# A change to a kernel

A Trainium2 kernel in raw Bass for eight cores. Each change is traced through the code before it is run; then its result is given, and at the end why.

## The inputs

From the reference program:

~~~python
D_MODEL = 1024
BATCH = 32
SEQ = 2048
DEPTH = 1
MIX_WIDTH = D_MODEL
POOL_WIDTH = MIX_WIDTH // 2
POOL_WINDOWS = (2, 4, 8, 16)
POOL_GROUPS = len(POOL_WINDOWS)
POOL_CH = POOL_WIDTH // POOL_GROUPS
SGU_WIDTH = MIX_WIDTH - POOL_WIDTH
SGU_HEADS = 4
SGU_HD = SGU_WIDTH // SGU_HEADS
CHUNK = 128
IN_COLS = POOL_WIDTH + 2 * SGU_WIDTH
D_FF = int(math.ceil((8 * D_MODEL / 3) / 256) * 256)
LN_EPS = 1e-5
DEEPNORM_ALPHA = float((2.0 * DEPTH) ** 0.25)
DEEPNORM_BETA = float((8.0 * DEPTH) ** -0.25)
kernel_name = "hybrid_pool_sgu_deepnorm_layer"
def setup_inputs(seed: int = 0) -> dict:
    key = jax.random.key(seed)
    ks = jax.random.split(key, 16)
    f32 = jnp.float32
    def nrm(k, shape, scale):
        return jax.random.normal(k, shape, f32) * scale
    return {
        "x": jax.random.normal(ks[0], (BATCH, SEQ, D_MODEL), f32),
        "w_in": nrm(ks[1], (DEPTH, D_MODEL, IN_COLS), D_MODEL ** -0.5),
        "pool_w": nrm(ks[2], (DEPTH, POOL_GROUPS, POOL_CH, POOL_CH), POOL_CH ** -0.5),
        "pool_scale": 1.0 + nrm(ks[3], (DEPTH, POOL_WIDTH), 0.1),
        "sgu_ln_g": 1.0 + nrm(ks[4], (DEPTH, SGU_WIDTH), 0.01),
        "sgu_ln_b": nrm(ks[5], (DEPTH, SGU_WIDTH), 0.01),
        "sgu_w": nrm(ks[6], (DEPTH, SGU_HEADS, CHUNK, CHUNK), CHUNK ** -0.5),
        "sgu_b": 1.0 + nrm(ks[7], (DEPTH, SGU_HEADS, CHUNK), 0.01),
        "w_out": nrm(ks[8], (DEPTH, MIX_WIDTH, D_MODEL), MIX_WIDTH ** -0.5 * DEEPNORM_BETA),
        "ln1_g": 1.0 + nrm(ks[9], (DEPTH, D_MODEL), 0.01),
        "ln1_b": nrm(ks[10], (DEPTH, D_MODEL), 0.01),
        "w_gate_up": nrm(ks[11], (DEPTH, D_MODEL, 2 * D_FF), D_MODEL ** -0.5),
        "w_down": nrm(ks[12], (DEPTH, D_FF, D_MODEL), D_FF ** -0.5 * DEEPNORM_BETA),
        "ln2_g": 1.0 + nrm(ks[13], (DEPTH, D_MODEL), 0.01),
        "ln2_b": nrm(ks[14], (DEPTH, D_MODEL), 0.01),
    }
~~~

## The kernel

This version passes the check below. Parts that the changes do not touch are left out, as marked.

~~~python
import numpy as np
from contextlib import ExitStack
import concourse.bass as bass
import concourse.mybir as mybir
from concourse.bass_utils import run_bass_kernel_spmd
F32 = mybir.dt.float32
F16 = mybir.dt.float16
AF = mybir.ActivationFunctionType
ALU = mybir.AluOpType
N_CORES = 8
D = 1024
SEQ = 2048
TOK = 4 * SEQ
T = 1024
NT = TOK // T
DFF = 2816
NJ = DFF // 128
NH = NJ // 2
ALPHA = float(2.0 ** 0.25)
EPS = 1e-5
WINDOWS = (2, 4, 8, 16)
class Once:
    def __init__(self, engine):
        self.engine = engine
        self.seen = {}
    def wait_ge(self, sem, value):
        if self.seen.get(sem.name, 0) < value:
            self.seen[sem.name] = value
            self.engine.wait_ge(sem, value)
SEMAPHORES = (
    "pv pp pu pg pgu pdn po pset "
    "av ap au as1 as2 as4 al1 al2 aq az afold "
    "dws dpw dBsg dbs dba dzv dsc dyl dcw dM dg1 dg2 ds1 da2 dm2 da1 dm1 dT dsum ddn das dnm1 dnm2 "
    "dx1 dy1 dx2 dy2 do dA "
    "qset qhalo qpad qv1 qv2 qa1 qb1 qc1 qa2 qb2 qpr "
    "tr0 tr1 tsmall tsb twoutp twouts tnorm "
    "tx00 tx01 tx1 tw0 tw1 tw2 tw3 tw4 tw5 tsin tsout"
).split()
GATE_HEAD = ((1, 0), (2, 0), (1, 1), (1, 2), (2, 1), (6, 0), (6, 1), (5, 0), (7, 0), (3, 0), (4, 0), (2, 2),
             (5, 1), (7, 1), (6, 2), (3, 1), (4, 1))
GATE_STEP = ((1, 0), (5, 1), (2, 0), (7, 1), (6, 0), (3, 1), (4, 1))
GATE_UP = GATE_HEAD + tuple((p, c - d) for c in range(3, NJ + 1) for p, d in GATE_STEP if c - d < NJ)
GATE_UP_AT = {x: i + 1 for i, x in enumerate(GATE_UP)}
N_GU = len(GATE_UP)
GU_BLOCK = {1: 0, 2: 1, 6: 2, 5: 3, 7: 4, 4: 5, 3: 6}
GU_SIDE = {1: "B11", 2: "B21", 6: "T2", 5: "T1", 7: "T3", 4: "T4", 3: "B22"}
GU_SUM = {5: 1, 7: 2, 6: 3, 3: 4}
HB = {"B11": 0, "B21": 1, "T3": 2, "B22": 3, "T1": 4, "T2": 5, "T4": 6}
XB = (5, 6, 7, 4)
YB = (0, 1, 2, 3)
PLAIN_BANKS = (5, 6, 7, 4, 0, 1, 2, 3)
KPARTS = ((0, 4), (4, 8), (8, 11))
KSPLIT = ((0, 2), (2, 4), (4, 6), (6, 8), (8, 10), (10, 11))
COVER = {0: (0, 1), 1: (1, 2, 3), 2: (3, 4, 5), 3: (5, 6)}
ENDS_ON = {0: 20, 1: 21, 2: 21, 3: 21, 4: 18, 5: 19, 6: 19}
IN_ORDER = (0, 1, 4, 5, 2, 3)
LAST = tuple(("dn", NT - 2, i) for i in range(9)) + tuple(("out", NT - 1, i) for i in range(4)) + tuple(
    ("dn", NT - 2, i) for i in range(9, 21))
LAST_SLOT = (4, 5, 6, 0, 1, 2, 3, 4, 5, 6, 0, 1, 2, 3, 0, 4, 5, 6, 1, 2, 3, 0, 4, 5, 6)
PREP_BUF = (0, 1, 2, 0, 1, 2, 0, 1, 0, 1, 0)
PREP_AT = (3, 5, 7, 9, 11, 13, 15, 17, 19)
def n_prep(q, k):
    return PREP_BUF[:k].count(q)
def n_gu(t, name, j):
    return t * N_GU + GATE_UP_AT[(name, j)]
def n_dn(t, phase, i):
    return (phase * 8 + i + 1) if t == 0 else 96 + 28 * (t - 1) + phase * 4 + i + 1
def n_plain(chunk):
    return 16 * ((1 if chunk % 6 == 5 else 2) + (2 if chunk >= 7 else 0))
def n_dd(t, i):
    return i + 1 if t == 0 else 16 + 28 * (t - 1) + i + 1
def n_q2(t, i):
    return 2 * t + i // 4 + 1 if t + 1 < NT or i < 4 else 2 * t + i - 2
def n_sq1(t, b):
    return 16 * t + b + 1 - (8 if t == NT - 1 else 0)
def n_sq2(t, i):
    return 16 * t + 9 + i + (8 if t == NT - 2 else 0)
def out_at(t, i):
    return (i // 8, i % 8) if t == NT - 1 else ((i // 4) % 2, i // 8 * 4 + i % 4)
def out_bank(t, i):
    return i % 4 if t == NT - 1 else i % 8
def row_slot(t, b):
    return b if b >= 4 or t % 2 == 0 else 8 + b
def chunk_table():
    at, had = {}, [0] * 7
    def put(key, slot):
        had[slot] += 1
        at[key] = (slot, had[slot])
    for t in range(NT):
        if t == NT - 2:
            for key, slot in zip(LAST, LAST_SLOT):
                put(key, slot)
            continue
        n = 21 if t else 12
        if t:
            for i in range(21):
                put(("dn", t, i), (4 + i) % 7)
        if t + 1 < NT:
            for i in range(4):
                put(("out", t + 1, i), (4 + n + i) % 7)
# ... lines 101 to 104 left out
CHUNK = chunk_table()
def build_nc():
    nc = bass.Bass("TRN2", target_bir_lowering=False)
    def din(name, shape):
        return nc.dram_tensor(name, list(shape), F32, kind="ExternalInput").ap()
# ... lines 110 to 127 left out
    w_gu_d = din("w_gate_up", [NJ, 128, 2048])
    w_dn_d = din("w_down", [NH, 128, 4, 512])
    cw_d = din("c_cw", [128, 4, 16])
    out_d = nc.dram_tensor("out", [TOK, D], F32, kind="ExternalOutput").ap()
    scr_gu = nc.dram_tensor("scr_gu", [NJ, 128, 3584], F16, kind="Internal").ap()
    scr_dn = nc.dram_tensor("scr_dn", [7, 128, NH * 512], F16, kind="Internal").ap()
    scr_in = nc.dram_tensor("scr_in", [6, 128, 2048], F16, kind="Internal").ap()
    scr_out = nc.dram_tensor("scr_out", [4, 128, 2048], F16, kind="Internal").ap()
    with ExitStack() as es:
        def sb(name, shape, dt):
            return es.enter_context(nc.sbuf_tensor("sb_" + name, list(shape), dt))
        aR = sb("a", [128, 2 * NJ * 512], F16)
        hT = sb("hT", [128, 7 * 2048], F16)
        H = sb("h", [128, 12, D], F32)
        M = sb("mix", [128, 8, T], F16)
        XS = sb("xs", [128, 8192], F16)
# ... lines 144 to 161 left out
        ps = es.enter_context(nc.psum_tensor("ps", [128, 8, 512], F32))
        S = {n: es.enter_context(nc.semaphore("s_" + n)) for n in SEMAPHORES}
        def several(name, n):
            return [es.enter_context(nc.semaphore(f"s_{name}{i}")) for i in range(n)]
# ... lines 166 to 172 left out
        def fv(region, byte_lo, n):
            return region[:, byte_lo // 2: byte_lo // 2 + 2 * n].bitcast(F32)
        def hv(region, byte_lo, n):
            return region[:, byte_lo // 2: byte_lo // 2 + n]
        def rw(s, lo=0, hi=2048):
            return ring[:, s * 2048 + lo: s * 2048 + hi]
        def rk4(s):
            return rw(s).rearrange("p (k c) -> p k c", k=4)
        def rk8(s):
            return rw(s).rearrange("p (k c) -> p k c", k=8)
# ... lines 183 to 186 left out
        A_HALF = NJ * 1024
        A11, A12, A21, A22 = 0, NH * 1024, A_HALF, A_HALF + NH * 1024
        E1 = 16384
        XP_O, XP_W, Y_O = 12288, 1280, 8192
        U_O, Z_O = A_HALF + 14336, A_HALF + 6144
# ... lines 192 to 199 left out
        def zrow(t, b):
            return hv(M2, b * 2048, D) if t == NT - 1 else z16[b]
        def hrow(t, b):
            return fv(XS, (b - 4) * 4096, D) if t == NT - 1 and b >= 4 else H[:, row_slot(t, b), :]
        def hTv(n, k0=0, k1=4):
            return hT[:, HB[n] * 2048 + k0 * 512: HB[n] * 2048 + k1 * 512]
        def h_side(n):
            return hTv(n).rearrange("p (k t) -> p k t", k=4)
# ... lines 208 to 212 left out
        def col(r, c):
            return st[:, r, c:c + 1]
        def cols(r0, n, c):
            return st[:, r0:r0 + n, c:c + 1]
        def row1(t, b):
            return (t % 2) * 8 + b
# ... lines 219 to 223 left out
        TMP = [tmp(t) for t in range(NT)]
        def a1v(j):
            return hv(aR, j * 1024, 512)
        def a2v(j):
            return hv(aR, A_HALF + j * 1024, 512)
# ... lines 229 to 233 left out
        def mixh(h, half):
            return M[:, 4 + h, half * 512:half * 512 + 512]
        def pe_program(e):
# ... lines 237 to 243 left out
            def in_slot(t, i):
                return 1 + i if t < 2 else CHUNK[("in", t, i)][0]
# ... lines 246 to 295 left out
            def in_stage(t):
                v_stage(t)
                p_stage(t)
                if t == 0:
                    for c in range(2):
                        u_stage(0, c, (2 * c, 2 * c + 1), [("ap", 2 * c + 1 + h) for h in range(2)])
                    setup()
                    u_stage(0, 2, (4, 5), (("afold", 8), ("afold", 1)))
                    u_stage(0, 3, (6, 7), (("afold", 2), ("afold", 3)))
                    return
                for c in range(4):
                    u_stage(t, c, (2 * c, 2 * c + 1), [("ap", 8 * t + 2 * c + 1 + h) for h in range(2)])
# ... lines 308 to 336 left out
            def out_stage(t):
                w.wait_ge(S["dM"], 4 * t + 4)
                for i in range(16):
                    dh, b = out_at(t, i)
                    w.wait_ge(S["dg2"], 8 * t + 4 * (b // 4) + 4)
                    if t == 0:
                        wv = [fold[:, dh * 2048:(dh + 1) * 2048], wouts[:, dh * 2048:(dh + 1) * 2048]]
                        w.wait_ge(S["afold"], 4 * dh + 4)
                        w.wait_ge(S["twouts"], 16)
                    else:
                        wv = []
                        for kh in range(2):
                            s, n = CHUNK[("out", t, dh * 2 + kh)]
                            w.wait_ge(t_chunk[s], 16 * n)
                            wv.append(rw(s))
                    if t == NT - 1 and i >= 4:
                        w.wait_ge(S["do"], 16 * t + i - 3)
                    elif t == NT - 1:
                        w.wait_ge(S["ddn"], n_dd(t - 1, 4 + i))
                    elif i >= 8:
                        w.wait_ge(S["do"], 16 * t + i - 7)
                    elif t == 0:
                        w.wait_ge(S["dg1"], i + 1)
                    elif t == 1:
                        w.wait_ge(S["ddn"], n_dd(0, 8 + (4, 5, 6, 7, 3, 0, 1, 2)[i]))
                    elif i < 4:
                        w.wait_ge(S["ddn"], n_dd(t - 1, 20 + i))
                    else:
                        w.wait_ge(S["ddn"], n_dd(t - 1, 24 + (3, 0, 1, 2)[i - 4]))
                    group(out_bank(t, i), [(M[:, k, b * 128:(b + 1) * 128], wv[k // 4][:, (k % 4) * 512:(k % 4) * 512 + 512])
                                  for k in range(8)]).then_inc(S["po"], 1)
# ... lines 368 to 419 left out
            def gate_up(t):
                k = 0
                for n, (name, j) in enumerate(GATE_UP):
                    product(t, name, j)
                    c = j if name in (1, 2, 6) else j + 1
                    if n >= len(GATE_HEAD) and name in (2, 3) and t + 1 < NT and k < 8:
                        bank = 5 + (7 - k) % 3
                        if k >= 3:
                            w.wait_ge(S["dg1"], 8 * (t + 1) + k - 2)
                        else:
                            w.wait_ge(S["au"], 8 * (t + 2))
                        gate(t + 1, k, bank)
                        k += 1
                    if c == NJ and t:
                        down(t, n - (N_GU - 4))
                    elif c == NJ:
                        plain_down(n - (N_GU - 4))
            def plain_down(n):
                chunk, b = n // 8, n % 8
                dh, k0 = chunk // 6, (chunk % 6) * 2
                k1 = min(k0 + 2, NH)
                s = (4 + chunk) % 7
                bank = PLAIN_BANKS[b]
                w.wait_ge(t_plain[s], n_plain(chunk))
                w.wait_ge(S["dm1" if b < 4 else "dm2"], k1 + NH)
                if chunk == 0:
                    if b < 3:
# ... lines 447 to 456 left out
                for k in range(k0, k1):
                    for x in range(2):
                        f = k + NH * (x if dh == 0 else 1 - x)
                        o = (b // 4) * A_HALF + f * 1024 + (b % 4) * 256
                        pairs.append((hv(aR, o, 128), rv[:, k - k0, x, :]))
                group(bank, pairs, k0 == 0, k1 == NH).then_inc(S["pdn"], 1)
            def down(t, n):
                phase, i = (0, n % 4) if n < 12 else ((n - 8) // 4, n % 4)
                k0, k1 = KPARTS[n // 4] if n < 12 else (0, NH)
                base = t - 1
                bank = (XB if phase in (0, 2, 4, 6) else YB)[i]
                for c in range(k0 // 4, (k1 + 3) // 4):
                    s, had = CHUNK[("dn", t, 3 * phase + c)]
                    w.wait_ge(t_chunk[s], 16 * had)
                if phase == 0:
                    src = hv(aR, A11, NH * 512)
                    w.wait_ge(S["dm1"], NJ * t + k1)
                    if k0 == 0 and i < 3:
                        w.wait_ge(S["dg1"], 8 * min(t + 2, NT))
                    elif k0 == 0:
                        w.wait_ge(S["ds1"], NJ * (t + 1))
                elif phase == 1:
                    src = hv(aR, A12, NH * 512)
                    w.wait_ge(S["dm1"], NJ * (t + 1))
                    w.wait_ge(S["al2"], NJ * (t + 1))
                    w.wait_ge(S["da1"], NJ * (t + 1))
                elif phase == 2:
                    src = hv(aR, A11, NH * 512)
                    w.wait_ge(S["das"], 24 * base + 18)
                    w.wait_ge(S["ddn"], n_dd(t, i))
                elif phase == 3:
                    src = hv(aR, A21, NH * 512)
                    if t + 2 == NT:
                        w.wait_ge(S["do"], 16 * (t + 1) + 13 + i)
                    else:
                        w.wait_ge(S["ddn"], n_dd(t, 4 + i))
                elif phase == 4:
                    src = hv(hT, E1, NH * 512)
                    w.wait_ge(S["ddn"], n_dd(t, 8 + i))
                elif phase == 5:
                    src = hv(aR, A22, NH * 512)
                    w.wait_ge(S["dm2"], NJ * (t + 1))
                    w.wait_ge(S["ddn"], n_dd(t, 12 + i))
                else:
                    src = hv(aR, A12, NH * 512)
                    w.wait_ge(S["das"], 24 * base + 24)
                    w.wait_ge(S["ddn"], n_dd(t, 16 + i))
                pairs = []
                for k in range(k0, k1):
                    s = CHUNK[("dn", t, 3 * phase + k // 4)][0]
                    pairs.append((src[:, k * 512 + i * 128: k * 512 + i * 128 + 128], rk4(s)[:, k % 4, :]))
                ins = group(bank, pairs, k0 == 0 and phase in (0, 1, 3), k1 == NH)
                if k1 == NH:
                    ins.then_inc(S["pdn"], 1)
            in_stage(0)
# ... lines 512 to 596 left out
            def gate_up(t):
                copy1(t, 0)
                copy1(t, 1)
                silu1(t, 0)
                silu1(t, 1)
                copy2(t, 0)
                copy2(t, 1)
                copy4(t, 0)
                copy1(t, 2)
                silu2(t, 0)
                silu1(t, 2)
                copy4(t, 1)
                copy2(t, 2)
                silu2(t, 1)
                for c in range(3, NJ + 1):
                    if c < NJ:
                        copy1(t, c)
                    copy4(t, c - 1)
                    if c < NJ:
                        silu1(t, c)
                        copy2(t, c)
                    silu2(t, c - 1)
                    if t == NT - 1 and c < 7:
                        square2(t - 1, c + 1)
            def in_stage(t):
                p = t - 1
                for b in range(8):
                    gelu_v(t, b)
                    if t and b >= 3:
                        normalise(p, b)
                for q in range(8):
                    copy_p(t, q)
                if t == 0:
                    for q in range(4):
                        gelu_u(0, q, q)
                    for i in range(8):
                        w.wait_ge(S["pset"], i + 2)
                        w.wait_ge(S["dzv"], 8)
                        e.activation(out=fold[:, i * 512:(i + 1) * 512], in_=ps[:, (5 + i) % 8, :],
                                     func=AF.Copy).then_inc(S["afold"], 1)
                    for q in range(4, 8):
                        gelu_u(0, q, q)
                    return
                for q in range(8):
                    gelu_u(t, q, q)
            def out_stage(t):
                if t:
                    for i in range(4, 8):
                        square2(t - 1, i)
                for b in range(4):
                    square1(t, b)
                for b in range(3):
                    normalise(t, b)
                for b in range(4, 8):
                    square1(t, b)
# ... lines 652 to 672 left out
        def dve_program(e):
            w = Once(e)
            def tt(out, in0, in1, op):
                return e.tensor_tensor(out=out, in0=in0, in1=in1, op=op)
# ... lines 677 to 692 left out
            def v_normal(t, b):
                w.wait_ge(S["qv2"], 4 * t + b // 2 + 1)
                e.tensor_scalar(out=zv[:, b, :], in0=gv[b % 4], scalar1=stv[:, b, 6:7], scalar2=stv[:, b, 9:10],
                                op0=ALU.subtract, op1=ALU.mult).then_inc(S["dzv"], 1)
            def pool_scan(t, g):
                odd, win = t % 2, WINDOWS[g]
                w.wait_ge(S["ap"], 8 * t + 2 * g + 2)
                w.wait_ge(S["qpad"], 4 * t + g + 1)
                w.wait_ge(S["dM"], 4 * t + g)
                if odd:
                    w.wait_ge(S["dyl"], 4 * (t // 2) + g + 1)
                e.tensor_tensor_scan(out=yv, data0=xp[:, g, 16:1040], data1=xp[:, g, 16 - win:1040 - win],
                                     initial=ylast[:, g:g + 1] if odd else 0.0, op0=ALU.add,
                                     op1=ALU.subtract).then_inc(S["dsc"], 1)
                w.wait_ge(S["dsc"], 4 * t + g + 1)
                if not odd:
                    e.tensor_copy(out=ylast[:, g:g + 1], in_=yv[:, T - 1:T]).then_inc(S["dyl"], 1)
                    w.wait_ge(S["tsmall"], 16 * 9)
                    tt(yv[:, 0:16], yv[:, 0:16], cw[:, g, :], ALU.mult).then_inc(S["dcw"], 1)
            def pool_mix(t, g):
                if t % 2 == 0:
                    w.wait_ge(S["dcw"], 4 * (t // 2) + g + 1)
                e.scalar_tensor_tensor(out=M[:, g, :], in0=xp[:, g, 16:1040], scalar=-float(WINDOWS[g]), in1=yv,
                                       op0=ALU.mult, op1=ALU.add).then_inc(S["dM"], 1)
# ... lines 717 to 734 left out
            def mean2(t, i):
                b = (4, 5, 6, 7, 0, 1, 2, 3)[i]
                if t == 0:
                    w.wait_ge(S["ddn"], 16)
                elif b >= 4:
                    w.wait_ge(S["ddn"], n_dd(t, 20 + b - 4))
                else:
                    w.wait_ge(S["ddn"], n_dd(t, 24 + b))
                e.tensor_scalar(out=col(16 + b, 2), in0=col(16 + b, 0), scalar1=col(16 + b, 1), scalar2=-1.0 / D,
                                op0=ALU.add, op1=ALU.mult).then_inc(S["dnm2"], 1)
# ... lines 745 to 756 left out
            def gain2(t, i):
                b = (4, 5, 6, 7, 0, 1, 2, 3)[i]
                hb = hrow(t, b)
                w.wait_ge(S["tnorm"], 16 * 4)
                w.wait_ge(S["aq"], n_sq2(t, i))
                e.scalar_tensor_tensor(out=hb, in0=hb, scalar=col(16 + b, 2), in1=g2B[:], op0=ALU.add,
                                       op1=ALU.mult).then_inc(S["dx2"], 1)
            def shift2(t, i):
                b = (4, 5, 6, 7, 0, 1, 2, 3)[i]
                hb = hrow(t, b)
                w.wait_ge(S["tnorm"], 16 * 4)
                w.wait_ge(S["qb2"], n_q2(t, i))
                w.wait_ge(S["dx2"], 8 * t + i + 1)
                e.scalar_tensor_tensor(out=hb, in0=hb, scalar=col(16 + b, 5), in1=b2B[:], op0=ALU.mult,
                                       op1=ALU.add).then_inc(S["dy2"], 1)
            def out_row(t, i):
# ... lines 773 to 778 left out
                e.scalar_tensor_tensor(out=hh, in0=hh, scalar=ALPHA, in1=ps[:, out_bank(t, i), :], op0=ALU.mult, op1=ALU.add,
                                       accum_out=st[:, rr, dh:dh + 1]).then_inc(S["do"], 1)
            def affine(t, half):
                w.wait_ge(S["tsmall"], 16 * 9)
                w.wait_ge(S["tr%d" % half], 64 * (t + 1))
                for k in range(8):
                    v = hTv((("B11", "T3"), ("B21", "B22"))[k // 4][half], k % 4, k % 4 + 1)
                    e.tensor_scalar(out=v, in0=v, scalar1=g1T[:, k:k + 1], scalar2=b1T[:, k:k + 1], op0=ALU.mult,
                                    op1=ALU.add).then_inc(S["dA"], 1)
            def operand_sums(t, lo, hi):
                for n in range(lo, hi):
                    out, in0, in1, a, needs = (("T1", "T3", "B11", 0, 0), ("T2", "B22", "T1", 0, 1),
                                               ("T1", "T3", "B11", 2, 0), ("T2", "B22", "T1", 2, 3),
                                               ("T3", "B22", "T3", 0, 1), ("T4", "B21", "T2", 0, 2),
                                               ("T3", "B22", "T3", 2, 3), ("T4", "B21", "T2", 2, 4))[n]
                    w.wait_ge(S["dA"], 16 * t + 16)
                    if needs:
                        w.wait_ge(S["dT"], 8 * t + needs)
                    tt(hTv(out, a, a + 2), hTv(in0, a, a + 2), hTv(in1, a, a + 2),
                       ALU.subtract).then_inc(S["dT"], 1)
# ... lines 799 to 802 left out
                tt(gblk(j, 3), gblk(j, 6), gblk(j, 5), ALU.add).then_inc(S["dsum"], 1)
                tt(gblk(j, 4), gblk(j, 0), gblk(j, 6), ALU.subtract).then_inc(S["dsum"], 1)
                w.wait_ge(S["dsum"], n + 1)
                tt(gblk(j, 2), gblk(j, 3), gblk(j, 0), ALU.subtract).then_inc(S["dsum"], 1)
                w.wait_ge(S["dsum"], n + 3)
                tt(gblk(j, 6), gblk(j, 1), gblk(j, 2), ALU.subtract).then_inc(S["dsum"], 1)
            def add1(t, j):
                w.wait_ge(S["as1"], NJ * t + j + 1)
                w.wait_ge(S["pgu"], n_gu(t, 2, j))
                tt(TMP[t][0][j % 2], ps[:, 4, :], TMP[t][0][j % 2], ALU.add).then_inc(S["ds1"], 1)
            def add2(t, j):
                w.wait_ge(S["as4"], NJ * t + j + 1)
                w.wait_ge(S["pgu"], n_gu(t, 7, j))
                tt(a2v(j), ps[:, 3, :], TMP[t][2][j % 2], ALU.add).then_inc(S["da2"], 1)
            def times2(t, j):
                w.wait_ge(S["da2"], NJ * t + j + 1)
                w.wait_ge(S["al2"], NJ * t + j + 1)
                tt(a2v(j), a2v(j), TMP[t][4][j % 2], ALU.mult).then_inc(S["dm2"], 1)
            def add_and_times1(t, j):
                w.wait_ge(S["as2"], NJ * t + j + 1)
                w.wait_ge(S["pgu"], n_gu(t, 4, j))
                if j == 0 and t + 1 < NT:
                    w.wait_ge(S["qhalo"], 4 * ((t + 1) // 2 + 1))
                if t == 1 and j == 15:
                    w.wait_ge(t_preps[2], 16 * n_prep(2, NH))
                tt(a1v(j), ps[:, 3, :], TMP[t][1][j % 2], ALU.add).then_inc(S["da1"], 1)
                w.wait_ge(S["da1"], NJ * t + j + 1)
                w.wait_ge(S["al1"], NJ * t + j + 1)
                tt(a1v(j), a1v(j), TMP[t][3][j % 2], ALU.mult).then_inc(S["dm1"], 1)
            def aside(t, c, part):
                if t == 0 and part == 0 and 3 <= c < NJ - 1:
                    weight_sums(c + 1)
                if t + 1 < NT and 3 <= c < 7:
                    gate(t + 1, 2 * (c - 3) + part, 5 + (7 - 2 * (c - 3) - part) % 3)
                elif t + 1 == NT and part == 0 and 3 <= c < 15:
                    if c < 7:
                        shift2(t - 1, c - 3)
                    else:
                        (gain2 if c < 11 else shift2)(t - 1, 4 + (c - 7) % 4)
                elif t > 1 and part == 0 and 7 <= c < 11:
                    shift2(t - 1, c - 3)
                elif part and t and 7 <= c < 23:
                    (gain1 if (c - 7) % 2 == 0 else shift1)(t, (c - 7) // 2)
            def gate_up(t):
                if t == 0:
                    weight_sums(0)
                    weight_sums(1)
                add1(t, 0)
                add1(t, 1)
                if t == 0:
                    weight_sums(2)
                add2(t, 0)
                times2(t, 0)
                add_and_times1(t, 0)
                add1(t, 2)
                add2(t, 1)
                if t == 0:
                    weight_sums(3)
                times2(t, 1)
                add_and_times1(t, 1)
                for c in range(3, NJ + 1):
                    aside(t, c, 0)
                    if c < NJ:
                        add1(t, c)
                    add2(t, c - 1)
                    aside(t, c, 1)
                    times2(t, c - 1)
                    add_and_times1(t, c - 1)
            def down_row(t, phase, i):
                b, dh, first, last, bank = ((i, 0, 1, 0, XB), (i, 0, 0, 1, YB), (4 + i, 0, 1, 0, XB), (4 + i, 1, 1, 0, YB),
                                            (4 + i, 1, 0, 1, XB), (4 + i, 0, 0, 1, YB), (i, 1, 1, 1, XB))[phase]
                hh = hrow(t, b)[:, dh * 512:(dh + 1) * 512]
                w.wait_ge(S["dy1"], 8 * t + b + 1)
                w.wait_ge(S["pdn"], n_dn(t, phase, i))
                if not first:
                    w.wait_ge(S["ddn"], n_dd(t, 4 * (phase - 1) + i if phase < 5 else 8 + i))
                ins = e.scalar_tensor_tensor(out=hh, in0=hh, scalar=ALPHA if first else 1.0, in1=ps[:, bank[i], :],
                                             op0=ALU.mult, op1=ALU.add,
                                             **({"accum_out": st[:, 16 + b, dh:dh + 1]} if last else {}))
                ins.then_inc(S["ddn"], 1)
# ... lines 883 to 891 left out
                def v(region, o):
                    return hv(region, o + f0 * 1024, (f1 - f0) * 512)
# ... lines 894 to 910 left out
            def down(t):
# ... lines 912 to 919 left out
                        mean2(0, i)
                    for i in range(4):
                        gain2(0, i)
                    return
                for which in range(2):
                    for n in range(6):
                        act_sum(t, which, n)
                for i in range(4):
                    down_row(t, 0, i)
                for n in range(3):
                    act_sum(t, 2, n)
                down_row(t, 1, 0)
                for n in range(3, 6):
                    act_sum(t, 2, n)
                for i in range(1, 4):
                    down_row(t, 1, i)
                for i in range(4):
                    act_sum(t, 3, i)
                    down_row(t, 2, i)
                if t == NT - 2:
                    for n in range(4, 6):
                        act_sum(t, 3, n)
                    for i in range(16):
                        out_row(t + 1, i)
                        if i >= 8:
                            mean1(t + 1, i - 8)
                    for i in range(4):
                        down_row(t, 3, i)
                else:
                    for i in range(2):
                        act_sum(t, 3, 4 + i)
                        down_row(t, 3, i)
                    for i in range(2, 4):
                        down_row(t, 3, i)
                for phase in range(4, 6):
                    for i in range(4):
                        down_row(t, phase, i)
                        if phase == 5:
                            mean2(t, i)
                for i in range(4):
                    gain2(t, i)
                    down_row(t, 6, i)
                if t == NT - 2:
                    for i in range(4, 8):
                        mean2(t, i)
                    for half in range(2):
                        affine(t + 1, half)
                    operand_sums(t + 1, 0, 8)
            def out_stage(t):
                if t:
                    for i in range(4, 8):
                        mean2(t - 1, i)
                for i in range(16):
                    out_row(t, i)
                    if t and i < 4:
                        shift2(t - 1, i)
                    elif t and i in (5, 7, 9, 11):
                        gain2(t - 1, 4 + (i - 5) // 2)
                    if i >= 12:
                        mean1(t, i - 8)
                    elif 4 <= i < 8:
                        mean1(t, i - 4)
            def in_stage(t):
                for b in range(8):
                    v_stats(t, b)
                    if b % 2 == 1 and b > 1:
                        v_normal(t, b - 3)
                        v_normal(t, b - 2)
                    if t == 2 and b in (5, 7):
                        shift2(0, 4 + (b - 5) // 2)
                v_normal(t, 6)
                v_normal(t, 7)
                for i in range(6, 8):
                    if t == 2:
                        shift2(0, i)
                for g in range(4):
                    if t and g < 2:
                        affine(t - 1, g)
                        if g:
                            operand_sums(t - 1, 0, 8)
                    pool_scan(t, g)
                    pool_mix(t, g)
                    if t == 0 and g == 0:
                        setup_early()
                    if t == 0 and g == 1:
                        setup_bias()
            in_stage(0)
            for k in range(8):
                gate(0, k, k)
            out_stage(0)
            in_stage(1)
            for t in range(NT):
                gate_up(t)
                down(t)
                if t + 1 == NT:
                    for i in range(4):
                        shift2(t, i)
                    for i in range(4, 8):
                        mean2(t, i)
                    for i in range(4, 8):
                        gain2(t, i)
                        shift2(t, i)
                    break
                if t + 2 < NT:
                    out_stage(t + 1)
                    in_stage(t + 2)
        def pool_program(e):
            w = Once(e)
            e.memset(nhalf[:], -0.5).then_inc(S["qset"], 1)
            def v_rstd(t, p):
                def c(i):
                    return stv[:, 2 * p:2 * p + 2, i:i + 1]
                w.wait_ge(S["dba"], 8 * t + 2 * p + 2)
                e.tensor_scalar(out=c(8), in0=c(7), scalar1=1.0, scalar2=EPS, op0=ALU.mult,
                                op1=ALU.add).then_inc(S["qv1"], 1)
# ... lines 1035 to 1049 left out
            def norm2(t, i, n):
                r = 16 + (4, 5, 6, 7, 0, 1, 2, 3)[i]
                done = n_q2(t, i + n - 1)
                w.wait_ge(S["aq"], n_sq2(t, i + n - 1))
                e.tensor_scalar(out=cols(r, n, 4), in0=cols(r, n, 3), scalar1=1.0 / D, scalar2=EPS, op0=ALU.mult,
                                op1=ALU.add).then_inc(S["qa2"], 1)
                w.wait_ge(S["qa2"], done)
                e.tensor_tensor(out=cols(r, n, 5), in0=cols(r, n, 4),
                                in1=nhalf[:, 0:n].rearrange("p (n o) -> p n o", o=1), op=ALU.pow).then_inc(S["qb2"], 1)
            def pads(t, g):
                w.wait_ge(S["pp"], 8 * t + 2 * g + 1)
                if t % 2:
                    w.wait_ge(S["qhalo"], 4 * (t // 2) + g + 1)
                    e.tensor_copy(out=xp[:, g, 0:16], in_=halo[:, g, :]).then_inc(S["qpad"], 1)
                else:
                    e.memset(xp[:, g, 0:16], 0.0).then_inc(S["qpad"], 1)
                    w.wait_ge(S["ap"], 8 * t + 2 * g + 2)
                    e.tensor_copy(out=halo[:, g, :], in_=xp[:, g, 1024:1040]).then_inc(S["qhalo"], 1)
            def in_stage(t):
                for p in range(4):
                    v_rstd(t, p)
                for g in range(4):
                    pads(t, g)
            def load_x(t, half):
                if t > 1:
                    if t == 2:
                        w.wait_ge(S["pdn"], 8 * (4 + 4 * half) + 1)
                    else:
                        w.wait_ge(S["pdn"], n_dn(t - 2, 2 + 2 * half, 0))
                    w.wait_ge(S["dm1"], NJ * (t - 1))
                    w.wait_ge(S["dm2"], NJ * (t - 1))
                else:
                    w.wait_ge(S["pu"], 8)
                e.dma_start(out=XS[:, half * 4096:(half + 1) * 4096], in_=xT_d[t, half]).then_inc(t_x[half], 16)
            def load_prep(k):
                q = PREP_BUF[k]
                if k < 2:
                    w.wait_ge(t_store[2 * q], 16)
                    w.wait_ge(t_store[2 * q + 1], 16)
                elif k == 2:
                    w.wait_ge(S["dM"], 4 * 3)
                else:
                    w.wait_ge(t_preps[q], 16 * n_prep(q, k))
                e.dma_start(out=prep_v(q, 0, 4), in_=w_dn_d[k].rearrange("p b c -> p (b c)")).then_inc(t_prep[q], 16)
            def sums_prep(k):
                q = PREP_BUF[k]
                w.wait_ge(t_prep[q], 16 * n_prep(q, k + 1))
                for o, (out, in0, in1) in enumerate(((4, 3, 0), (5, 2, 4), (3, 2, 3), (6, 1, 5))):
                    if o:
                        w.wait_ge(S["qpr"], 4 * k + o)
                    e.tensor_tensor(out=prep_v(q, out), in0=prep_v(q, in0), in1=prep_v(q, in1),
                                    op=ALU.subtract).then_inc(S["qpr"], 1)
            e.dma_start(out=rw(1), in_=w_in_d[0]).then_inc(S["tw0"], 16)
            e.dma_start(out=XS[:, 0:2048], in_=xT_d[0, 0, :, 0:2048]).then_inc(S["tx00"], 16)
            e.dma_start(out=rw(2), in_=w_in_d[1]).then_inc(S["tw1"], 16)
            e.dma_start(out=XS[:, 2048:4096], in_=xT_d[0, 0, :, 2048:4096]).then_inc(S["tx01"], 16)
            w.wait_ge(S["tw0"], 16)
            e.dma_start(out=XS[:, 4096:8192], in_=xT_d[0, 1]).then_inc(S["tx1"], 16)
            e.dma_start(out=rw(3), in_=w_in_d[4]).then_inc(S["tw4"], 16)
            w.wait_ge(S["tw1"], 16)
            e.dma_start(out=rw(4), in_=w_in_d[5]).then_inc(S["tw5"], 16)
            w.wait_ge(S["tx00"], 16)
            w.wait_ge(S["tx01"], 16)
            e.dma_start(out=rw(5), in_=w_in_d[2]).then_inc(S["tw2"], 16)
            e.dma_start(out=rw(6), in_=w_in_d[3]).then_inc(S["tw3"], 16)
            e.dma_start(out=sb16, in_=sbB_d).then_inc(S["tsb"], 16)
            e.dma_start(out=woutp.rearrange("p (g c) -> p g c", g=4), in_=w_outp_d).then_inc(S["twoutp"], 16)
            w.wait_ge(S["pv"], 1)
            e.dma_start(out=wouts.rearrange("p (d h c) -> p d h c", d=2, h=4), in_=w_outs_d).then_inc(S["twouts"], 16)
            in_stage(0)
            load_x(1, 0)
            load_x(1, 1)
            norm1(0, 0)
            norm1(0, 1)
            in_stage(1)
            for j in range(NJ):
                s = j % 4
                if j >= 4:
                    w.wait_ge(S["pgu"], n_gu(0, 4, j - 4))
# ... lines 1129 to 1138 left out
            for chunk in range(12):
                dh, k0 = chunk // 6, (chunk % 6) * 2
                k1 = min(k0 + 2, NH)
                s = (4 + chunk) % 7
                if chunk < 7:
                    w.wait_ge(S["pgu"], n_gu(0, 4, ENDS_ON[s]))
                    if s == 5:
                        w.wait_ge(S["pgu"], n_gu(0, 4, 18))
                    for u in range(4):
                        if s in COVER[u]:
                            for q in range(2):
                                w.wait_ge(t_gus[u][q], 16 * (6 if u < 2 else 5))
                else:
                    w.wait_ge(S["pdn"], 8 * (chunk - 7) + 8)
                rv = rw(s, 0, (k1 - k0) * 1024).rearrange("p (k b c) -> p k b c", k=k1 - k0, b=2)
                for k in range(k0, k1):
                    e.dma_start(out=rv[:, k - k0, :, :], in_=w_dn_d[k, :, 2 * dh:2 * dh + 2, :]).then_inc(t_plain[s], 16)
                if chunk == 11:
                    load_x(2, 0)
                    load_x(2, 1)
            for t in range(NT):
                if t:
                    if t + 2 < NT:
                        load_x(t + 2, 0)
                        load_x(t + 2, 1)
                if t == NT - 2:
                    norm1(t + 1, 0)
                    norm1(t + 1, 1)
                norm2(t, 0, 4)
                if t + 1 == NT:
                    for i in range(4, 8):
                        norm2(t, i, 1)
                    break
                norm2(t, 4, 4)
                if t + 2 < NT:
                    norm1(t + 1, 0)
                    norm1(t + 1, 1)
                if t + 2 < NT:
                    in_stage(t + 2)
                if t == 0:
                    for k in range(3):
                        load_prep(k)
                    for k in range(NH):
                        sums_prep(k)
                        if k < 5:
                            load_prep(k + 3)
                        elif 6 <= k < NH - 2:
                            load_prep(k + 2)
        def sp_program(e):
            w = Once(e)
            def transposes(t):
                for b in range(8):
                    w.wait_ge(S["az"], 8 * t + b + 1)
                    o = HB["B11" if b < 4 else "T3"] * 2048
                    v = hT[:, o:o + 4096].rearrange("p (k t) -> p k t", k=8)
                    e.dma_start_transpose(out=v[:, :, (b % 4) * 128:(b % 4) * 128 + 128],
                                          in_=zrow(t, b)).then_inc(S["tr%d" % (b // 4)], 16)
            def load_rows(t, b):
                s = row_slot(t, b)
                if t == 0:
                    w.wait_ge(S["pp"], b + 1)
                elif t == NT - 1 and b >= 4:
                    w.wait_ge(S["dm1"], NJ * t)
                    w.wait_ge(S["dm2"], NJ * t)
                elif b >= 4:
                    w.wait_ge(t_store[s], 16 * t)
                elif t == 1:
                    w.wait_ge(S["po"], 16)
                    w.wait_ge(S["tsout"], 16 * 4)
                else:
                    w.wait_ge(t_store[s], 16 * (t // 2))
                    if t == 2:
                        w.wait_ge(t_preps[0], 16 * n_prep(0, NH))
                        w.wait_ge(t_preps[1], 16 * n_prep(1, NH))
                r0 = t * T + b * 128
                e.dma_start(out=hrow(t, b), in_=x_d[r0:r0 + 128, :]).then_inc(t_row[s], 16)
            def store_rows(t, i):
                b = (4, 5, 6, 7, 0, 1, 2, 3)[i]
                s, r0 = row_slot(t, b), t * T + b * 128
                w.wait_ge(S["dy2"], 8 * t + i + 1)
                e.dma_start(out=out_d[r0:r0 + 128, :], in_=hrow(t, b)).then_inc(t_store[s], 16)
            def load_gate_up(t, j):
                s = j % 4
                if j >= 4:
                    w.wait_ge(S["pgu"], n_gu(t, 4, j - 4))
                elif t + 1 == NT:
                    w.wait_ge(S["pdn"], n_dn(t - 1, 5 if s < 2 else 6, 3))
# ... lines 1226 to 1235 left out
            def store_gate_up(j):
                s = j % 4
                for q, i, n in ((0, 0, 3), (1, 3, 4)):
                    w.wait_ge(S["dsum"], j * 4 + 3 + q)
                    e.dma_start(out=scr_gu[j, :, i * 512:(i + n) * 512], in_=gblk(j, i, n)).then_inc(t_gus[s][q], 16)
            def store_prep(k):
                q = PREP_BUF[k]
                w.wait_ge(S["qpr"], 4 * k + 4)
                e.dma_start(out=scr_dn[:, :, k * 512:(k + 1) * 512].rearrange("i p c -> p i c"),
                            in_=prep_v(q, 0, 7).rearrange("p (i c) -> p i c", i=7)).then_inc(t_preps[q], 16)
            def released(key):
# ... lines 1247 to 1250 left out
                else:
                    w.wait_ge(S["po"], 16 * t + 8 * (n // 2) + 8)
            def load_down(t, n):
                s = CHUNK[("dn", t, n)][0]
                phase, c = n // 3, n % 3
                if t == NT - 2 and n >= 7:
                    released(("dn", t, n))
                elif n < 7:
                    w.wait_ge(S["pgu"], n_gu(t, 4, ENDS_ON[s]))
                else:
                    w.wait_ge(S["pdn"], n_dn(t, (n - 7) // 3, 3))
                k0, k1 = KPARTS[c]
                if t == 1:
                    for q in range(3):
                        w.wait_ge(t_preps[q], 16 * n_prep(q, k1))
                e.dma_start(out=rw(s, 0, (k1 - k0) * 512),
                            in_=scr_dn[(0, 1, 5, 3, 4, 6, 2)[phase], :, k0 * 512:k1 * 512]).then_inc(t_chunk[s], 16)
            def load_out(t, n):
                s = CHUNK[("out", t, n)][0]
# ... lines 1270 to 1279 left out
                if n >= 3:
                    w.wait_ge(S["po"], 16 * (t - 1) + (12, 12, 16)[n - 3])
                elif t == 2:
                    w.wait_ge(S["pdn"], 8 * (9 + n) + 8)
                else:
                    w.wait_ge(S["pdn"], n_dn(t - 2, 6, 3))
                w.wait_ge(S["tsin"], 16 * 6)
                e.dma_start(out=rw(s), in_=scr_in[IN_ORDER[n]]).then_inc(t_chunk[s], 16)
            w.wait_ge(S["tw0"], 16)
            for dst, src in ((sgT[:], sgT_d), (scaleT[:], scaleT_d), (cw[:], cw_d), (g1T[:], g1T_d), (b1T[:], b1T_d),
                             (sguw32.rearrange("p (h t) -> p h t", h=4), sguwT_d),
                             (mask32.rearrange("p (h t) -> p h t", h=4), maskT_d),
                             (bs32.rearrange("p (h t) -> p h t", h=4), bsB_d),
                             (pw32.rearrange("p (g c) -> p g c", g=4), poolwT_d)):
                e.dma_start(out=dst, in_=src).then_inc(S["tsmall"], 16)
            for b in range(8):
                load_rows(0, b)
            for i, c in ((4, 2), (6, 3), (8, 0), (10, 1), (12, 4), (14, 5)):
                w.wait_ge(S["po"], i + 1)
                if i == 10:
                    for n in range(2):
                        w.wait_ge(S["afold"], 4)
                        e.dma_start(out=scr_out[n], in_=(fold, wouts)[n][:, 0:2048]).then_inc(S["tsout"], 16)
                e.dma_start(out=scr_in[c], in_=rw(1 + IN_ORDER.index(c))).then_inc(S["tsin"], 16)
            w.wait_ge(S["afold"], 8)
            for n in range(2, 4):
                e.dma_start(out=scr_out[n], in_=(fold, wouts)[n % 2][:, 2048:4096]).then_inc(S["tsout"], 16)
            w.wait_ge(S["pv"], 10)
            for dst, src in ((g1B, g1B_d), (b1B, b1B_d), (g2B, g2B_d), (b2B, b2B_d)):
                e.dma_start(out=dst[:], in_=src).then_inc(S["tnorm"], 16)
            transposes(0)
            for t in range(NT):
                for j in range(NJ):
                    if t:
                        load_gate_up(t, j)
                    if t == 0:
                        store_gate_up(j)
                    if t == 0 and 8 <= j < 12:
                        load_rows(1, j - 8)
                    elif 1 < t < NT - 1 and 15 <= j < 19:
                        load_rows(t + 1, j - 15)
                    if t + 1 == NT and (7 <= j < 11 or 14 <= j < 18):
                        store_rows(t - 1, j - 7 if j < 11 else j - 10)
                    elif t > 1 and t + 1 < NT and 11 <= j < 15:
                        store_rows(t - 1, j - 7)
                    elif t == 1 and j < 4:
                        store_rows(0, 4 + j)
                    if t == 1:
                        for k in range(9):
                            if PREP_AT[k] == j:
                                store_prep(k)
                if t == 1:
                    store_prep(9)
                    load_down(1, 0)
                    load_down(1, 1)
                    store_prep(10)
                    for n in range(2, 4):
                        load_down(1, n)
                    for b in range(4):
                        load_rows(2, b)
                if t == NT - 2:
                    for n, (name, u, chunk) in enumerate(LAST):
                        if n == 7:
                            for b in range(4, 8):
                                load_rows(t + 1, b)
                        (load_down if name == "dn" else load_out)(u, chunk)
                    transposes(t + 1)
                    continue
                if t:
                    for n in range(4 if t == 1 else 0, 21):
                        load_down(t, n)
                if t + 1 == NT:
                    break
                for n in range(4):
                    load_out(t + 1, n)
                for i in range(4):
                    store_rows(t, i)
                if t + 2 < NT:
                    for n in range(3):
                        load_in(t + 2, n)
                for b in range(4, 8):
                    load_rows(t + 1, b)
                if t + 2 < NT:
                    for n in range(3, 6):
                        load_in(t + 2, n)
                    transposes(t + 1)
            for i in range(8):
                store_rows(NT - 1, i)
            for s in range(12):
                w.wait_ge(t_store[s], 16 * (NT if 4 <= s < 8 else NT // 2))
        with nc.Block() as block:
            @block.sync
            def _(e):
                sp_program(e)
            @block.scalar
            def _(e):
                act_program(e)
            @block.vector
            def _(e):
                dve_program(e)
            @block.gpsimd
            def _(e):
                pool_program(e)
            @block.tensor
            def _(e):
                pe_program(e)
# ... lines 1386 to 1396 left out
def _bcast(v, n=128):
    v = np.asarray(v, dtype=np.float32).reshape(1, -1)
    return np.ascontiguousarray(np.broadcast_to(v, (n, v.shape[1])))
_NC_CACHE = {}
def kernel(x, w_in, pool_w, pool_scale, sgu_ln_g, sgu_ln_b, sgu_w, sgu_b,
# ... lines 1402 to 1413 left out
    wg = np.stack([wg[:, :, 0, 0], wg[:, :, 0, 1], wg[:, :, 1, 1], wg[:, :, 1, 0]], axis=2)
    wd = f(w_down)[0].reshape(2, NH, 128, 2, 512).transpose(1, 2, 0, 3, 4)
    wd = np.stack([wd[:, :, 0, 0], wd[:, :, 1, 0], wd[:, :, 1, 1], wd[:, :, 0, 1]], axis=2)
    shared = {
# ... lines 1418 to 1444 left out
~~~

## The check

Each version is built for the chip and then run in the instruction-level simulator with its race detector on. The run must end, and the outputs must be finite and agree with the reference within bounds. A version can fail by a data race, a semaphore race, a deadlock, NaN or inf, wrong values, a read of memory that it has not written, or a refusal by the build. The simulator fills memory that was never written with NaN and refuses most reads of bytes that still belong to an earlier tile.

## Change 1, to the kernel above

~~~diff
--- before.py
+++ after.py
@@ -839,8 +839,12 @@
                         shift2(t - 1, c - 3)
                     else:
                         (gain2 if c < 11 else shift2)(t - 1, 4 + (c - 7) % 4)
-                elif t > 1 and part == 0 and 7 <= c < 11:
-                    shift2(t - 1, c - 3)
+                elif t + 1 < NT and part == 0 and c == 7:
+                    pool_scan(t + 1, 3)
+                elif t + 1 < NT and part == 0 and c == 8:
+                    pool_mix(t + 1, 3)
+                elif t > 1 and part == 0 and 9 <= c < 13:
+                    shift2(t - 1, c - 5)
                 elif part and t and 7 <= c < 23:
                     (gain1 if (c - 7) % 2 == 0 else shift1)(t, (c - 7) // 2)
             def gate_up(t):
@@ -956,15 +960,17 @@
                         down_row(t, phase, i)
                         if phase == 5:
                             mean2(t, i)
+                    if t == NT - 2 and phase == 4:
+                        affine(t + 1, 0)
+                        affine(t + 1, 1)
+                    elif t == NT - 2:
+                        operand_sums(t + 1, 0, 8)
                 for i in range(4):
                     gain2(t, i)
                     down_row(t, 6, i)
                 if t == NT - 2:
                     for i in range(4, 8):
                         mean2(t, i)
-                    for half in range(2):
-                        affine(t + 1, half)
-                    operand_sums(t + 1, 0, 8)
             def out_stage(t):
                 if t:
                     for i in range(4, 8):
@@ -992,7 +998,7 @@
                 for i in range(6, 8):
                     if t == 2:
                         shift2(0, i)
-                for g in range(4):
+                for g in range(3 if t else 4):
                     if t and g < 2:
                         affine(t - 1, g)
                         if g:
@@ -1316,12 +1322,12 @@
                         store_gate_up(j)
                     if t == 0 and 8 <= j < 12:
                         load_rows(1, j - 8)
-                    elif 1 < t < NT - 1 and 15 <= j < 19:
-                        load_rows(t + 1, j - 15)
+                    elif 1 < t < NT - 1 and 17 <= j < 21:
+                        load_rows(t + 1, j - 17)
                     if t + 1 == NT and (7 <= j < 11 or 14 <= j < 18):
                         store_rows(t - 1, j - 7 if j < 11 else j - 10)
-                    elif t > 1 and t + 1 < NT and 11 <= j < 15:
-                        store_rows(t - 1, j - 7)
+                    elif t > 1 and t + 1 < NT and 13 <= j < 17:
+                        store_rows(t - 1, j - 9)
                     elif t == 1 and j < 4:
                         store_rows(0, 4 + j)
                     if t == 1:
@@ -1342,8 +1348,9 @@
                         if n == 7:
                             for b in range(4, 8):
                                 load_rows(t + 1, b)
+                        elif n == 20:
+                            transposes(t + 1)
                         (load_down if name == "dn" else load_out)(u, chunk)
-                    transposes(t + 1)
                     continue
                 if t:
                     for n in range(4 if t == 1 else 0, 21):
~~~

### Trace

1. The diff, hunk by hunk.
 - `aside`: at part 0, `c == 7` issues `pool_scan(t + 1, 3)` and `c == 8` issues `pool_mix(t + 1, 3)`, for t up to NT-2. They touch `xp` group 3, `yv`, `M[:, 3, :]`, `dsc`, `dyl`, `dcw`, `dM`. The middle `shift2` calls move from c 7..10 to c 9..12.
 - DVE `down`: at t = NT-2, `affine(t + 1, ...)` moves to after phase 4 and `operand_sums` to after phase 5 (hT, `dA`, `dT`).
 - DVE `in_stage`: `range(3 if t else 4)`, so group 3 leaves `in_stage` for t > 0.
 - SP: row loads move from j 15..18 to 17..20, and row stores from j 11..14 to 13..16.
 - SP: `transposes(t + 1)` is issued before entry n = 20 of `LAST` rather than after the list.

2. The `shift2` indices. Previously c = 7..10 gave i = 4..7. Now c = 9..12 with `c - 5` gives i = 4..7. The guard still has t > 1, and t + 1 == NT is taken by an earlier branch for 3 <= c < 15. At t > 1, c = 7 and 8 go to the pool calls and nothing is lost. Part 1 of c = 7 still reaches `gain1`, since the new branches demand part 0. The counts close.

3. SP rows. Stores: j = 13..16 with `j - 9` gives i = 4..7, as before. Loads: j = 17..20 with `j - 17` gives b = 0..3. A load for t > 2 waits `t_store[s]`, whose stores were issued earlier on the same queue. `store_rows(t - 1, 4)` at j = 13 waits on `dy2`, produced by DVE at c = 9. That needs gate weights only up to about j = 9, which were issued earlier. No loop there.

4. Are the new operands of the moved scan intact at c = 7? `Y_O` is 8192 and `XP_O` is 12288; `a1v(j)` starts at byte 1024*j of aR. If those offsets lie in aR, `yv` (1024 elements) would meet `a1v(8)` first, written at c = 9, after `pool_mix` at c = 8. The views themselves are on left-out lines, so the exact overlap is not settled. What the printed lines show is consistent: the wait on `qhalo` before `add_and_times1(t, 0)` guards the halo copy out of `xp`.

5. Scan semaphores. `pool_scan(t, 3)` waits `dM` >= 4t + 3, met by groups 0..2 in `in_stage(t)`. `qpad` and `ap` come from tile t's input stage, run ahead of `gate_up(t - 1)`. `pool_mix` carries the increment of `dM`, so the running count is still 4 per tile, but its fourth arrival is now inside `gate_up(t - 1)`. Every reader of `dM` must therefore be examined.

6. Readers of `dM` in printed code: PE `out_stage(t)` waits 4t + 4; `pool_scan` waits 4t + g; Pool `load_prep` at `k == 2` waits `4 * 3` = 12.
 - PE `out_stage(1)` wants 8. The eighth increment comes from `pool_mix(1, 3)` in DVE `gate_up(0)`, and DVE's `out_stage(1)` comes after `down(0)`. Nothing shown makes that early enough to matter.
 - `load_prep(2)` wants 12. Tile 0 supplies 4 in `in_stage(0)`. Tile 1 supplies 3 in `in_stage(1)` and 1 in `gate_up(0)`, giving 8. Tile 2 supplies 3 in `in_stage(2)`, giving 11. The twelfth is `pool_mix(2, 3)`, now at c = 8 of DVE `gate_up(1)`. Before the change it came from `in_stage(2)`, which DVE runs before `gate_up(1)`.

7. Does anything needed to reach c = 8 of `gate_up(1)` depend on `load_prep(2)`? Pool's order at t = 0 is `for k in range(3): load_prep(k)` and only then `sums_prep(0)`. So Pool stands at `load_prep(2)` with `dM` at 11, and no `qpr` increment has been made: `sums_prep` is the printed source of `qpr`.
 SP at t = 1: `PREP_AT` is (3, 5, 7, ...). At j = 3, after `load_gate_up(1, 3)` and `store_rows(0, 7)`, SP runs `store_prep(0)`, which does `w.wait_ge(S["qpr"], 4)`. With `qpr` at 0, SP stops there. `load_gate_up(1, 4)` is the next trip of the same loop and is not issued.

8. Can DVE reach c = 8 with only blocks j = 0..3 loaded? In `gate_up(1)`, c = 3 runs `add1(1, 3)`, which waits `pgu` >= `n_gu(1, 2, 3)`. At c = 4 it runs `add1(1, 4)`, waiting for `n_gu(1, 2, 4)`, the count reached when PE finishes product 2 of block 4. Block 4 of tile 1 comes only through `if t: load_gate_up(t, j)` on SP; the Pool loop over `NJ` precedes the tile loop and serves tile 0. The body of `product` and part of `load_gate_up` are left out. The weights do live in four slots (`s = j % 4`) reloaded per block, and a PE product that did not await its slot's load would read block 0's weights or race. Thus PE waits for block 4, DVE waits at `add1(1, 4)`, and `pool_mix(2, 3)` at c = 8 is not reached.

9. Is there another exit? Could `qpr` reach 4 before `load_prep(2)`? No: the three loads precede every `sums_prep`. Could `Once` skip the wait for 12? Only if Pool had already waited `dM` for that value; no other printed Pool line waits on `dM`. Could SP pass `store_prep(0)`? It waits on one queue in program order and has no earlier value of `qpr` seen. Is the `dM` target met by another increment? PE's target of 4 per tile and `pool_scan`'s 4t + g both say four per tile, so 12 is precisely the last mix of tile 2.
 The cycle is: DVE (needs PE, block 4) → SP load of block 4 → `store_prep(0)` → Pool `qpr` → `load_prep(2)` → `dM` 12 → DVE. The Trainium skill's hang page names an unsatisfiable set of semaphore waits as a usual cause of a hang at kernel level.

10. Remaining places. `affine(NT - 1, ...)` waits `tr0`/`tr1`, and `transposes` now precedes the load for the last phase-6 chunk. A transpose waits `az`, made by ACT's `normalise`, whose lines are left out. hT at E1 is the phase 4 operand, and the B11/T3 sides sit at bytes 0 to 16383, below E1, while B21 onward shares later blocks by `HB`. All this is in tile NT-2 = 6, long after tile 1, so it does not decide the first failure.

11. Weighing. The cycle of steps 6 to 9 does not depend on timing: `dM` stands at 11 while all four queues wait in order. It falls in tile 1, ahead of the tail edits. A race on the moved scan's buffers in `gate_up(0)` would come earlier, but step 4 shows none. The forecast is a deadlock.

Verdict before the run: it deadlocks (chance of passing: 3 in 100).

### Result

The version deadlocked.

~~~text
DeadlockException: Deadlock detected!
simulate(): machine quiescent with 5 timeline(s) still parked — deadlock:
  Core 0: PE waits for SP, SP waits for PL, PL waits for DVE, DVE waits for PE.
  Core 0: PE is stuck at I-13854 (EventSemaphore, just before kernel.py:241): s_gu0_0 (Sem191) is 16 and must be >= 32. SP I-290 (DMACopy, kernel.py:1241) would add 16, but comes 4 instructions after I-286, where SP is stuck; 40 more instructions would add to it.
  Core 0: SP is stuck at I-286 (EventSemaphore, just before kernel.py:1250): s_qpr (Sem158) is 0 and must be >= 4. PL I-11009 (TensorTensor, kernel.py:1106) would add 1, but comes 3 instructions after I-11006, where PL is stuck; 43 more instructions would add to it.
  Core 0: PL is stuck at I-11006 (EventSemaphore, just before kernel.py:1099): s_dM (Sem128) is 11 and must be >= 12. DVE I-6035 (TensorScalarPtr, kernel.py:715) would add 1, but comes 97 instructions after I-5938, where DVE is stuck; 20 more instructions would add to it.
  Core 0: DVE is stuck at I-5938 (EventSemaphore, just before kernel.py:722): s_pg (Sem103) is 18 and must be >= 19. PE I-13874 (Matmult, kernel.py:333) would add 1, but comes 20 instructions after I-13854, where PE is stuck; 45 more instructions would add to it.
  Core 0: ACT is stuck at I-2024 (EventSemaphore, just before kernel.py:576): s_pgu (Sem104) is 178 and must be >= 179. PE I-13859 (Matmult, kernel.py:241) would add 1, but comes 5 instructions after I-13854, where PE is stuck; 1053 more instructions would add to it.
~~~

## Trying a fix

Steps 6 to 9 found this cycle: s_dM at 11 of 12 holds load_prep(2), s_qpr at 0 holds store_prep(0), and s_gu0_0 at 16 of 32 holds PE. The wait for 12 stays; sums 0 and 1 and loads 3 and 4 must precede it.

~~~diff
--- before.py
+++ after.py
@@ -1183,7 +1183,9 @@
                     in_stage(t + 2)
                 if t == 0:
-                    for k in range(3):
+                    for k in range(2):
                         load_prep(k)
                     for k in range(NH):
+                        if k == 2:
+                            load_prep(2)
                         sums_prep(k)
                         if k < 5:
~~~

Stores 0 and 1 no longer need s_dM at 12. SP issues block 7 before waiting at j = 7 for sums 2, and DVE needs nothing past block 7 to reach pool_mix(2, 3) at c = 8. The qpr order and the loads' order within each buffer stay as they were. The risk is a second fault in left-out buffer views or in the moved tail, hidden so far by the early deadlock. Chance of passing: 80 in 100.

The patched version passed the check.

The run confirms that the patched version finishes and agrees with the reference; it was not run on a chip. The patch cures the cycle and undoes no line of the change; load 2 loses its place ahead of sums 0 and 1. "Loads 3 and 4 must precede it" is false: sums 0 and 1 must, but `load_prep(2)` could stand directly after `sums_prep(1)`, since loads 3 and 4 feed only stores 3 and 4, at j = 9 and 11. That order was not run.

## Why change 1 failed

The rule is in the code: each queue waits in order on real semaphores, so a wait must not stand ahead of work that the counted increment itself needs. In the original kernel the same Pool wait was safe, because `in_stage(2)` made the twelfth increment before `gate_up(1)`. A chip would likely hang too: the Trainium skill's hang page lists unsatisfiable waits as a cause. Not run.

The trace in hindsight. The forecast was right. Steps 6, 7 and 9 decided it.

Step 8: "DVE waits at `add1(1, 4)`" is false. `aside` comes first, and its gate for tile 2, k = 2, needs `s_pg` 19 (16 + 3); the message has 18. The step's conclusion, that DVE does not reach c = 8 without block 4, holds.

Step 10: "precedes the load for the last phase-6 chunk" is true but loose: `transposes` precedes entry 20 of `LAST`, `("dn", 6, 16)` of phase 5, and every entry after it. "B21 onward shares later blocks" is false: B21 is at bytes 4096 to 8191, below E1; T1 is first, at 16384.

Step 11's "step 4 shows none" rested on left-out views; the patched version, which keeps the moved scan and the tail edits, passed. Step 8's PE wait rested on left-out `product`; the message settles it.

To carry over. When a change moves an instruction that increments a counted semaphore to a later stage, list each wait on that count and check whether anything that must run before the increment in its new place needs, directly or through other queues, work queued behind that wait. Work that comes after the increment in the same stage may need it: in the patched version the later blocks of `gate_up(1)` do.
